# A change to a kernel

A Trainium2 kernel in Tile. Each change is traced through the code before it is run; then its result is given, and at the end why.

## The inputs

From the reference program:

~~~python
D_MODEL = 1024
BATCH = 1
SEQ = 1024
DEPTH = 1
CHUNK = 64
D_MIX = D_MODEL
GM_GROUPS = 8
GM_GROUP_DIM = 64
GM_WIDTH = GM_GROUPS * GM_GROUP_DIM
GM_BLOCK = 128
DN_HEADS = 4
DN_HEAD_DIM = 128
DN_WIDTH = DN_HEADS * DN_HEAD_DIM
DN_CONV = 4
D_IN = 2 * GM_WIDTH + 4 * DN_WIDTH + 2 * DN_HEADS
D_FF = 2816
EPS = 1e-6
kernel_name = "hybrid_gmlp_gated_deltanet_macaron"
_drawn_inputs = setup_inputs
def setup_inputs(seed: int = 0) -> dict:
    key = jax.random.key(seed)
    ks = jax.random.split(key, 24)
    f32 = jnp.float32
    L = DEPTH
    def nrm(k, shape, scale):
        return jax.random.normal(k, shape, f32) * scale
    def gain(k, shape):
        return 1.0 + 0.05 * jax.random.normal(k, shape, f32)
    dt = jnp.exp(jax.random.uniform(ks[13], (L, DN_HEADS), f32, math.log(1e-3), math.log(1e-1)))
    return {
        "x": jax.random.normal(ks[0], (BATCH, SEQ, D_MODEL), f32),
        "ffn1_norm": gain(ks[1], (L, D_MODEL)),
        "ffn1_w_gate": nrm(ks[2], (L, D_MODEL, D_FF), D_MODEL ** -0.5),
        "ffn1_w_up": nrm(ks[3], (L, D_MODEL, D_FF), D_MODEL ** -0.5),
        "ffn1_w_down": nrm(ks[4], (L, D_FF, D_MODEL), D_FF ** -0.5),
        "mix_norm": gain(ks[5], (L, D_MODEL)),
        "w_in": nrm(ks[6], (L, D_MODEL, D_IN), D_MODEL ** -0.5),
        "gm_ln_g": gain(ks[7], (L, GM_WIDTH)),
        "gm_ln_b": nrm(ks[8], (L, GM_WIDTH), 0.02),
        "gm_w_s": nrm(ks[9], (L, GM_GROUPS, GM_BLOCK, GM_BLOCK), GM_BLOCK ** -0.5),
        "gm_b_s": 1.0 + nrm(ks[10], (L, GM_GROUPS, GM_BLOCK), 0.1),
        "dn_conv_w": nrm(ks[11], (L, DN_CONV, 3 * DN_WIDTH), DN_CONV ** -0.5),
        "dn_a_log": jnp.log(jax.random.uniform(ks[12], (L, DN_HEADS), f32, 1.0, 16.0)),
        "dn_dt_bias": dt + jnp.log(-jnp.expm1(-dt)),
        "dn_norm": gain(ks[14], (L, DN_HEAD_DIM)),
        "w_out": nrm(ks[15], (L, D_MIX, D_MODEL), D_MIX ** -0.5),
        "ffn2_norm": gain(ks[16], (L, D_MODEL)),
        "ffn2_w_gate": nrm(ks[17], (L, D_MODEL, D_FF), D_MODEL ** -0.5),
        "ffn2_w_up": nrm(ks[18], (L, D_MODEL, D_FF), D_MODEL ** -0.5),
        "ffn2_w_down": nrm(ks[19], (L, D_FF, D_MODEL), D_FF ** -0.5),
        "final_norm": gain(ks[20], (D_MODEL,)),
    }
def setup_inputs(seed=0):
    import zlib
    import numpy as np
    out = dict(_drawn_inputs(seed))
    spreads = {}
    factors = {'gm_ln_g': 3.557, 'gm_ln_b': 8.0, 'dn_norm': 3.428, 'ffn2_norm': 3.485}
    for name, (base, spread) in spreads.items():
        noise = np.random.default_rng([zlib.crc32(name.encode()), seed]).standard_normal(out[name].shape)
        drawn = base * np.exp(spread * noise) if base else spread * noise
        out[name] = __import__('jax').numpy.asarray(drawn.astype(out[name].dtype))
    for name, factor in factors.items():
        out[name] = (out[name] * factor).astype(out[name].dtype)
    return out
~~~

## The kernel

This version passes the check below. Parts that the changes do not touch are left out, as marked.

~~~python
from types import SimpleNamespace
from functools import partial
from itertools import chain, cycle, islice, zip_longest
from contextlib import ExitStack
import concourse.bass as bass
import concourse.tile as tile
from concourse import mybir
from concourse._compat import with_exitstack
F32 = mybir.dt.float32
F32R = mybir.dt.float32r
AF = mybir.ActivationFunctionType
ALU = mybir.AluOpType
PSUM = bass.MemoryType.PSUM
DRAM = bass.MemoryType.DRAM
P = 128
T = 1024
D = 1024
KC = 8
NCH = 22
HEADS = 4
EPS = 1e-6
C_ID, C_TRI, C_REM, C_ALL, C_ML, C_MA = range(6)
NCONST = 6
@with_exitstack
def block_kernel(ctx: ExitStack, tc, a, out):
    nc = tc.nc
    def pool(stack, name, bufs=1, space=None):
        kw = {} if space is None else {"space": space}
        return stack.enter_context(tc.tile_pool(name=name, bufs=bufs, reuse_waits="tile", **kw))
    cp = pool(ctx, "cp")
# ... lines 31 to 34 left out
    ident = cp.tile([P, P], F32, tag="ident", name="ident")
    half = cp.tile([P, 8], F32, tag="half", name="half")
    nc.vector.memset(half, -0.5)
    def bank(p, tag):
        return p.tile([P, 512], F32, tag=tag, name=tag)
    def mm(*args, **kw):
        nc.tensor.matmul(*args, **kw)
    def mm3(o, lh, ll, rh, rl, first, last, **kw):
        mm(o, lh, rh, start=first, stop=False, **kw)
        mm(o, lh, rl, start=False, stop=False, **kw)
        mm(o, ll, rh, start=False, stop=last, **kw)
    def split(h, l, src):
        nc.scalar.copy(h, src)
        nc.vector.tensor_tensor(l, src, h, op=ALU.subtract)
    def grow(name):
        g = cp.tile([P, D], F32, tag="grow", name="grow")
        nc.scalar.dma_start(g, a[name].to_broadcast([P, D]))
        return g
    def rpow(o, i, w):
        nc.gpsimd.tensor_tensor(o, i, half[:, :w], op=ALU.pow)
    def rstd_of(src, junk, n):
        ms = sm.tile([P, 1], F32, tag="ms", name="ms", bufs=4)
        nc.scalar.activation(junk, src, AF.Square, accum_out=ms)
        rs = sm.tile([P, 1], F32, tag="rs", name="rs", bufs=4)
        nc.vector.tensor_scalar(rs, ms, 1.0 / n, EPS, op0=ALU.mult, op1=ALU.add)
        rpow(rs, rs, 1)
        return rs
    def normed(xt, g, xn, junk=None):
        rs = rstd_of(xt, xn if junk is None else junk, D)
        nc.vector.scalar_tensor_tensor(xn, xt, rs, g, op0=ALU.mult, op1=ALU.mult)
        return xn
    def act_tile(p=ap, tag="actT", name="actT", dt=F32R, **kw):
        return p.tile([P, 2, 4, 512], dt, tag=tag, name=name, **kw)
    def acts():
        return [[act_tile() for _ in range(2)] for _ in range(2)]
    def transposed(pp, blk):
        ps = bank(*pp)
        for i in range(4):
            nc.tensor.transpose(ps[:, i * P:(i + 1) * P], blk(i), ident)
        return ps.rearrange("p (c n) -> p c n", c=4)
    def to_T(pp, blk, tt, dst):
        sl = slice(tt * P, tt * P + P)
        for q in range(2):
            pv = transposed(pp, lambda i: blk(q * 4 + i))
            nc.scalar.copy(dst[q][:, 0, :, sl], pv)
            nc.vector.tensor_tensor(dst[q][:, 1, :, sl], pv, dst[q][:, 0, :, sl], op=ALU.subtract)
    class Combos:
        def __init__(self, g, qp, bp):
            self.g, self.qp, self.bp, self.B, self.f = g, qp, bp, {}, {}
        def put(self, n, i, src, eng):
            if n not in self.B:
                if n in ("T1", "T3", "B21"):
                    self.B[n] = act_tile(self.bp, "cmb", n, bufs=3)
                else:
                    self.B[n] = act_tile(name=n)
            t = self.B[n][:, :, :, i * P:i * P + P]
            nc.scalar.copy(t[:, 0], src)
            eng.tensor_tensor(t[:, 1], src, t[:, 0], op=ALU.subtract)
        def sums(self):
            return [self.qp.tile([P, 2, 512], F32, tag="post", name="f", bufs=4) for _ in range(2)]
        def blocks(self, i, pp, xns, uv, b12=None, late=False, eng=nc.gpsimd):
            def tr(j, q):
                return transposed(pp, lambda c: xns[j][:, (q * 4 + c) * P:(q * 4 + c + 1) * P])
# ... lines 98 to 103 left out
            nc.vector.tensor_tensor(t1, b12p, t3, op=ALU.subtract)
            if b12 is not None:
                for k in range(2):
                    t = b12[k][:, :, :, i % 2 * P:i % 2 * P + P]
# ... lines 108 to 129 left out
        def late(self, i):
            _, _, t2, t4 = self.f[i]
            self.put("T2", i, t2, nc.vector)
            yield
            self.put("T4", i, t4, nc.gpsimd)
            yield
    def together(*parts, n=None):
        for _ in islice(zip_longest(*parts), n):
            pass
    def ffn(cb, wgu, wd, ps, rp, gp, qp, bp, start, load_xts, emit, before={}):
        A, X = (ps[0], "mm"), (ps[1], "ax")
        gu_s = {}
        B = cb.B
        hq = [dr.tile([P, 7, 2, 512], F32, tag=f"hq{i}", name=f"hq{i}") for i in range(6)]
        wq = [dr.tile([P, 4, 2, 512], F32, tag=f"wq{i}", name=f"wq{i}") for i in range(6)]
        hid = {}
        def whole(name):
            return xp.tile([P, 2, 512], F32, tag="x", name=name)
        def gtile(dt, name):
            return gp.tile([P, 2, 512], dt, tag="gsp", name=name, bufs=8)
        def load_gu(c, plain=False):
            raw = []
            for j in range(2):
                r = rp.tile([P, 2, 512], F32, tag="graw", name="graw", bufs=4)
                nc.sync.dma_start(r, wgu[c][:, j * 1024:(j + 1) * 1024].rearrange("p (s n) -> p s n", s=2))
                raw.append(r)
            a11, a12, a21, a22 = raw[0][:, 0], raw[0][:, 1], raw[1][:, 0], raw[1][:, 1]
            def comb(n, u, v, op):
                f = rp.tile([P, 512], F32, tag="sf", name=n, bufs=4)
                nc.gpsimd.tensor_tensor(f, u, v, op=op)
                return f
            def sp(n, src):
                t = gtile(F32R, "g" + n)
                split(t[:, 0], t[:, 1], src)
                return t.rearrange("p s (k n) -> p s k n", k=4)
            g = gu_s[c] = {}
            g["B11"] = sp("a11", a11)
            if plain:
                for n, src in (("a21", a21), ("a12", a12), ("a22", a22)):
                    g[n] = sp(n, src)
                    yield
                return
# ... lines 172 to 188 left out
        def products(p, wt, x, sl, first, last):
            for k in range(4):
                mm3(p, wt[:, 0, k], wt[:, 1, k], x(0, k, sl), x(1, k, sl), first and k == 0, last and k == 3, skip_group_check=True)
# ... lines 192 to 207 left out
        def post(n):
            return qp.tile([P, 2, 512], F32, tag="post", name=n, bufs=4)
# ... lines 210 to 212 left out
            def prod(p, n, first, last):
                products(p, g[n], lambda s, k, sl: B[n][:, s, k, sl], slice(0, 512), first, last)
# ... lines 215 to 234 left out
        def sub(o, u, v, op=ALU.subtract):
            nc.gpsimd.tensor_tensor(o, u, v, op=op)
        def weight_sums(q):
            raw = []
            for j in range(2):
                raw.append(whole("wd"))
                nc.sync.dma_start(raw[j], wd[2 * q + j].rearrange("p (s n) -> p s n", s=2))
            (b11, b12), (b21, b22) = ((r[:, 0], r[:, 1]) for r in raw)
            t12, t34 = whole("t12"), whole("t34")
            sub(t12[:, 0], b12, b11)
# ... lines 245 to 249 left out
        def hidden_sums(q):
            a, b = hid.pop(2 * q), hid.pop(2 * q + 1)
            s12, s34 = whole("s12"), whole("s34")
            h = hq[q // 2][:, :, q % 2]
            nc.sync.dma_start(h[:, 0], a[:, 0])
            nc.sync.dma_start(h[:, 1:3], b)
            sub(s12[:, 0], a[:, 1], b[:, 1], ALU.add)
            sub(s12[:, 1], s12[:, 0], a[:, 0])
            sub(s34[:, 0], a[:, 0], a[:, 1])
            sub(s34[:, 1], b[:, 0], s12[:, 1])
            for i, t in enumerate((s12, s34)):
                nc.sync.dma_start(h[:, 3 + 2 * i:5 + 2 * i], t)
# ... lines 262 to 274 left out
        def accu(t):
            return acc[t // 2][:, t % 2]
        def to_x(t, f):
            def ev(i, p):
                xv = xts[t + i][:, f * 512:f * 512 + 512]
                nc.vector.scalar_tensor_tensor(xv, p, 0.5, xv, op0=ALU.mult, op1=ALU.add)
            return ev
        def new_acc(i, p):
            nc.scalar.copy(accu(i), p)
        def end_acc(i, p):
            nc.vector.tensor_tensor(accu(i), p, accu(i), op=ALU.add)
            nc.scalar.mul(accu(i), accu(i), 0.5)
        def fold(t, f):
            for i in range(4):
                xv = xts[t + i][:, f * 512:f * 512 + 512]
                nc.gpsimd.tensor_tensor(xv, xv, accu(i), op=ALU.add)
        pending = []
        def emitting(t, ev):
            def f(i, p):
                ev(i, p)
                g = emit(t + i, xts[t + i])
                if g is not None:
                    pending.append(g)
            return f
        plan = (
            (0, (0, 0), A, True, False, new_acc, None),
            (4, 1, X, True, True, end_acc, None),
            (1, (1, 0), A, False, True, to_x(0, 0), partial(fold, 4, 1)),
            (3, 0, X, True, False, to_x(4, 1), partial(fold, 0, 1)),
            (5, 2, A, True, False, to_x(4, 1), partial(fold, 4, 0)),
            (6, (1, 1), X, False, True, emitting(0, to_x(0, 1)), None),
            (2, 3, A, False, True, emitting(4, to_x(4, 0)), None),
        )
        def prepare(l, r, u):
# ... lines 309 to 316 left out
            t = bp.tile([P, 2, 2, 2, 512], F32R, tag="cmb", name="unit", bufs=3)
# ... lines 318 to 320 left out
        def mms(p, t, un, first, last):
            u, n = un
            tsl = slice(t * P, t * P + P)
            for j in range(n):
                mm3(p, u[:, 0, 0, j, tsl], u[:, 1, 0, j, tsl], u[:, 0, 1, j], u[:, 1, 1, j],
                    first and j == 0, last and j == n - 1, skip_group_check=True)
        units = [(k, u) for k in range(7) for u in range(6)]
        ahead = []
        def get():
            while units and len(ahead) < 3:
                k, u = units.pop(0)
                ahead.append(prepare(plan[k][0], plan[k][1], u))
            return ahead.pop(0)
        banks = {}
        for k, (_, _, pp, first, last, ev, then) in enumerate(plan):
# ... lines 336 to 339 left out
            for u in range(n):
# ... lines 341 to 347 left out
                if (k, u) == (1, 2):
                    load_xts(xts)
            if then is not None:
                then()
        for f in pending:
# ... lines 353 to 361 left out
        for f in pending:
            f()
    def psums(stack, n):
        return [pool(stack, f"ps{i}", k, PSUM) for i, k in enumerate(n)]
    xdram = a["x"].rearrange("o (t p) d -> o t p d", p=P)[0]
    odram = out.rearrange("o (t p) d -> o t p d", p=P)[0]
    xd = dr.tile([8, P, D], F32, tag="xd", name="xd")
    def load_x(src, ts):
        xs = {}
        for t in ts:
            xs[t] = xp.tile([P, D], F32, tag="x", name="x")
            nc.sync.dma_start(xs[t], src[t])
        return xs
    nc.scalar.dma_start(ident, a["cst"][:, 0:P])
    xs = load_x(xdram, (0, 1))
    g = grow("ffn1_norm")
    xs.update(load_x(xdram, (4, 5)))
    with ExitStack() as f1:
        ps = psums(f1, (4, 4))
        rp = pool(f1, "rp")
        gp = pool(f1, "gp")
        qp = pool(f1, "qp")
        bp = pool(f1, "bp")
        cb = Combos(g, qp, bp)
        def start1(f):
            def xi(i):
                return xs[i], xs[i + 4]
            uv = [cb.sums() for _ in range(2)]
            for j in range(2):
                for i in range(2):
                    normed(xi(i)[j], g, xi(i)[j], uv[i][j])
            def b12():
                return [f.gtile(F32R, "B12").rearrange("p s (k n) -> p s k n", k=2) for _ in range(2)]
            weights = f.load_gu(0, True)
            next(weights)
            b = b12()
            parts = [cb.blocks(i, f.X, xi(i), uv[i], b) for i in range(2)]
            together(*parts, n=2)
            together(*parts, weights, n=2)
            xs.update(load_x(xdram, (2, 3, 6, 7)))
            f.gu_plain(slice(0, 256), b)
            rest = xi(2) + xi(3)
            ms = sm.tile([P, 4], F32, tag="ssk", name="ms4")
            for i, x in enumerate(rest):
                nc.scalar.activation(f.gtile(F32, "junk").rearrange("p s n -> p (s n)"), x, AF.Square, accum_out=ms[:, i:i + 1])
            rs = sm.tile([P, 4], F32, tag="rk", name="rs4")
            nc.vector.tensor_scalar(rs, ms, 1.0 / D, EPS, op0=ALU.mult, op1=ALU.add)
            rpow(rs, rs, 4)
            for i, x in enumerate(rest):
                nc.vector.scalar_tensor_tensor(x, x, rs[:, i:i + 1], g, op0=ALU.mult, op1=ALU.mult)
            together(*parts)
            b = b12()
            parts = [cb.blocks(i, f.X, xi(i), cb.sums(), b, eng=nc.vector) for i in range(2, 4)]
            together(*parts, n=4)
            f.gu_plain(slice(256, 512), b)
            together(*parts)
        st = {}
        def after(xts):
            st["gm"] = grow("mix_norm")
        def load_xts(xts):
            xts.update(load_x(xdram, range(8)))
        def to_mid(t, xt):
            nc.sync.dma_start(xd[t], xt)
            if t == 0:
                st["hT"] = acts()
            xn = gp.tile([P, D], F32, tag="gsp", name="xn", bufs=8)
            normed(xt, st["gm"], xn)
            return lambda: to_T((ps[1], "ax"), lambda c: xn[:, c * P:(c + 1) * P], t % 4, st["hT"][t // 4])
        ffn(cb, a["f1gu"], a["f1wd"], ps, rp, gp, qp, bp, start1, load_xts, to_mid, {2: [after]})
        hT = st["hT"]
    g2 = grow("ffn2_norm")
    with ExitStack() as mid:
        ps_a, ps_s, ps_m = psums(mid, (2, 1, 3))
        wp = pool(mid, "wp")
        ep = pool(mid, "ep")
        ts = pool(mid, "ts")
        up = pool(mid, "up")
        tl = pool(mid, "tl")
        lv = pool(mid, "lv")
        kp = pool(mid, "kp")
        yblk = middle(tc, nc, a, locals())
    with ExitStack() as f2:
        ps = psums(f2, (4, 4))
        bp = pool(f2, "bp")
        rp = pool(f2, "rp")
        gp = pool(f2, "gp")
        qp = pool(f2, "qp")
        order = ((0, 4, 1, 5), (2, 6, 3, 7))
        yT = acts()
        for i in range(2):
            for j, t in enumerate(order[i]):
                to_T((ps[1], "ax"), lambda c: yblk(t, c), j, yT[i])
        xs = load_x(xd, chain(*order))
        def w_out(i):
            for ch in range(4):
                ws = []
                for s in range(2):
                    raw = rp.tile([P, 2, 512], F32, tag="graw", name="graw", bufs=4)
                    nc.sync.dma_start(raw, a["wo"][ch][s].rearrange("p (q n) -> p q n", q=2))
                    for q in range(2):
                        w = gp.tile([P, 2, 512], F32R, tag="gsp", name="wo", bufs=8)
                        split(w[:, 0], w[:, 1], raw[:, q])
                        ws.append(w.rearrange("p s (k n) -> p s k n", k=2))
                yield
                banks = {t: bank(ps[0], "mm")[:, :256] for t in order[i]}
                steps = [(k, t) for k in range(KC // 2) for t in range(4)]
                if (i, ch) == (1, 3):
                    steps.sort(key=lambda s: s[1])
                for q, j in steps:
                    t = order[i][j]
                    for k in (2 * q, 2 * q + 1):
                        w, y = ws[q], yT[i][k // 4][:, :, k % 4, j * P:j * P + P]
                        mm3(banks[t], y[:, 0], y[:, 1], w[:, 0, k % 2], w[:, 1, k % 2], k == 0, k == KC - 1, skip_group_check=True)
                    if k == KC - 1:
                        xv = xs[t][:, ch * 256:ch * 256 + 256]
                        nc.vector.tensor_tensor(xv, xv, banks[t], op=ALU.add)
                yield
        cb = Combos(g2, qp, bp)
        pp = (ps[1], "ax")
        together(w_out(0))
        for t in order[0]:
            nc.sync.dma_start(xd[t], xs[t])
        def b12():
            ts = [gp.tile([P, 2, 512], F32R, tag="gsp", name="B12", bufs=8) for _ in range(2)]
            return [t.rearrange("p s (k n) -> p s k n", k=2) for t in ts]
        second = w_out(1)
        together(second, n=3)
        b = b12()
        for i in range(2):
            xi = xs[i], xs[i + 4]
            uv = cb.sums()
            for x, junk in zip(xi, uv):
                normed(x, g2, x, junk)
            together(cb.blocks(i, pp, xi, uv, b, late=True))
        together(second)
        for t in order[1]:
            nc.sync.dma_start(xd[t], xs[t])
        def start2(f):
            together(f.load_gu(0, True))
            f.gu_plain(slice(0, 256), b)
            xns = {}
            for i in range(2, 4):
                xns[i] = [xp.tile([P, D], F32, tag="x", name="xn") for _ in range(2)]
                for j in range(2):
                    normed(xs[i + 4 * j], g2, xns[i][j])
            c = b12()
            parts = [cb.blocks(2, pp, xns[2], cb.sums(), c)]
            together(*parts, n=4)
            together(cb.late(0), cb.late(1))
            parts.append(cb.blocks(3, pp, xns[3], cb.sums(), c))
            together(parts[1], n=4)
            f.gu_plain(slice(256, 512), c)
            together(*parts)
        st = {}
        def after(xts):
            st["gf"] = grow("final_norm")
        def load_xts(xts):
            xts.update(load_x(xd, range(8)))
        def fin(t, xt):
            o = gp.tile([P, D], F32, tag="gsp", name="o", bufs=8)
            if t < 7:
                normed(xt, st["gf"], o)
                nc.sync.dma_start(odram[t], o)
                return
            halves = slice(0, 512), slice(512, D)
            ms = sm.tile([P, 2], F32, tag="ms2", name="ms2")
            rs = sm.tile([P, 1], F32, tag="rs", name="rs", bufs=4)
            for i, f in enumerate(halves):
                nc.scalar.activation(o[:, f], xt[:, f], AF.Square, accum_out=ms[:, i:i + 1])
            nc.gpsimd.tensor_tensor(rs, ms[:, 0:1], ms[:, 1:2], op=ALU.add)
            nc.gpsimd.tensor_scalar(rs, rs, 1.0 / D, EPS, op0=ALU.mult, op1=ALU.add)
            rpow(rs, rs, 1)
            for f, eng in zip(halves, (nc.sync, nc.scalar)):
                nc.vector.scalar_tensor_tensor(o[:, f], xt[:, f], rs, st["gf"][:, f], op0=ALU.mult, op1=ALU.mult)
                eng.dma_start(odram[t][:, f], o[:, f])
        ffn(cb, a["f2gu"], a["f2wd"], ps, rp, gp, qp, bp, start2, load_xts, fin, {2: [after]})
BL = 32 * P + 32
def full(d, u):
    return d[u * 16:u * 16 + 16].rearrange("(t b) x -> t (b x)", t=4)[:, :P * P].rearrange("t (i n) -> i t n", n=P)
def diag(d):
    return d[:, :32 * P].rearrange("b (r n) -> b r n", n=P)[:, :, :32]
def middle(tc, nc, a, L):
    together = L["together"]
    ts, up, lv, kp, wp, xp, dr, sm, ep, late = (L[n] for n in ("ts", "up", "lv", "kp", "wp", "xp", "dr", "sm", "ep", "tl"))
    ps_m, ps_a, ps_s = L["ps_m"], L["ps_a"], L["ps_s"]
    hT, ident = L["hT"], L["ident"]
    bank, mm, mm3, split, rpow = L["bank"], L["mm"], L["mm3"], L["split"], L["rpow"]
    csa = kp.tile([P, NCONST - 1, P], F32, tag="kst", name="csa", bufs=3)
    nc.scalar.dma_start(csa, a["cst"][:, P:].rearrange("p (c n) -> p c n", n=P))
    def K(i):
        return csa[:, i - 1]
    def rows(name, w):
        t = ts.tile([P, max(w, 16)], F32, tag=name, name=name)[:, :w]
        nc.scalar.dma_start(t, a[name].to_broadcast([P, w]))
        return t
    alog = rows("dn_a_log", HEADS)
    dtb = rows("dn_dt_bias", HEADS)
    dnn = rows("dn_norm", P)
    cw = ts.tile([P, 12, 4], F32, tag="cw", name="cw")
    nc.scalar.dma_start(cw, a["convw"].rearrange("p (b j) -> p b j", b=12))
    turn = chain((0, 0), cycle((1, 0)))
    def load_w(src):
        raw = wp.tile([P, 1152], F32, tag=f"raw{next(turn)}", name="raw")[:, :src.shape[-1]]
        nc.sync.dma_start(raw, src)
        s = wp.tile([P, 2, src.shape[-1]], F32R, tag="wk", name="wk", bufs=4)
        split(s[:, 0], s[:, 1], raw)
        return s
    def token_major(srcs, n, evac, act, tiles=range(8)):
        for _ in token_steps(srcs, n, evac, act, tiles):
            pass
    def token_steps(srcs, n, evac, act, tiles=range(8), part=KC):
        ws = [load_w(s).rearrange("p s (k n) -> p s k n", k=4) for s in srcs]
        for t in tiles:
            h = act[t // 4]
            tsl = slice((t % 4) * P, (t % 4) * P + P)
            ps = bank(ps_m, "mm")
            for k in range(KC):
                w = ws[k // 4]
                mm3(ps[:, :n], h[k // 4][:, 0, k % 4, tsl], h[k // 4][:, 1, k % 4, tsl], w[:, 0, k % 4, :n], w[:, 1, k % 4, :n], k == 0, k == KC - 1)
                if (k + 1) % part == 0 and k < KC - 1:
                    yield
            evac(t, ps)
            yield
    sp = {n: dr.tile([8, P, 512], F32, tag="sp" + n, name="sp" + n) for n in "zvm"}
    def spill(n, ch, eng=None):
        def f(t, ps):
            e = ep.tile([P, 256], F32, tag="ev", name="ev", bufs=2)
            (eng or nc.vector.tensor_copy)(e, ps[:, :256])
            nc.sync.dma_start(sp[n][t][:, ch * 256:ch * 256 + 256], e)
        return f
    ba = ep.tile([P, 8, 8], F32, tag="ba", name="ba")
    def ev_z0(t, ps):
        spill("z", 0)(t, ps)
        nc.vector.tensor_copy(ba[:, t], ps[:, 256:264])
    token_major([a["wz0"][0], a["wz0"][1]], 264, ev_z0, hT)
    def sc(name, n=32):
        return ts.tile([P, n], F32, tag=name, name=name)
    def hv(t):
        return t.rearrange("p (h t) -> p h t", h=HEADS)
    bv = ba[:, :, 0:4].rearrange("p t h -> p h t")
    av = ba[:, :, 4:8].rearrange("p t h -> p h t")
    beta = sc("beta")
    nc.scalar.activation(hv(beta), bv, AF.Sigmoid)
    xa = sc("xa")
    nc.vector.tensor_tensor(hv(xa), av, dtb.unsqueeze(2).to_broadcast([P, HEADS, 8]), op=ALU.add)
    na = sc("na")
    nc.vector.tensor_scalar(na, xa, -1.0, None, op0=ALU.mult)
    nc.vector.tensor_tensor(na, na, xa, op=ALU.min)
    nc.scalar.activation(na, na, AF.Exp)
    nc.scalar.activation(alog, alog, AF.Exp)
    nc.scalar.activation(na, na, AF.Ln, bias=1.0)
    nc.vector.tensor_scalar(xa, xa, 0.0, None, op0=ALU.max)
    nc.vector.tensor_tensor(xa, xa, na, op=ALU.add)
    nc.vector.tensor_scalar(xa, xa, -1.0, None, op0=ALU.mult)
    nc.vector.tensor_tensor(hv(xa), hv(xa), alog.unsqueeze(2).to_broadcast([P, HEADS, 8]), op=ALU.mult)
    psg = bank(ps_a, "ax")
    for i, c in enumerate((C_TRI, C_REM, C_ALL)):
        mm(psg[:, i * 32:(i + 1) * 32], K(c), xa, start=True, stop=True)
    gc = sc("gc")
    nc.vector.tensor_copy(gc, psg[:, 0:32])
    ex = ts.tile([P, 3, 32], F32, tag="ex", name="ex")
    nc.scalar.activation(ex, psg[:, :96].rearrange("p (a b) -> p a b", a=3), AF.Exp)
    psr = bank(ps_a, "ax")
    nc.tensor.transpose(psr[:32, :P], gc, ident)
    gr = ts.tile([32, P], F32, tag="gr", name="gr")
    nc.vector.tensor_copy(gr, psr[:32, :P])
    grd = dr.tile([1, 32 * P], F32, tag="grd", name="grd")
    nc.scalar.dma_start(grd.rearrange("o (r n) -> (o r) n", n=P), gr)
    EL, EA = {}, {}
    def decay(h):
        EL[h], EA[h] = (xp.tile([P, 2, 512], F32, tag="x", name="E") for _ in range(2))
        for hf in range(2):
            cs = slice(h * 8 + hf * 4, h * 8 + hf * 4 + 4)
            grb = lv.tile([P, 512], F32, tag="VT", name="grb", bufs=4)
            nc.sync.dma_start(grb, grd[:, cs.start * P:cs.stop * P].to_broadcast([P, 512]))
            lv_, av_ = v4(EL[h][:, hf]), v4(EA[h][:, hf])
            def mask(i):
                return K(i).unsqueeze(1).to_broadcast([P, 4, P])
            nc.vector.tensor_tensor(av_, v4(grb), b4(gc[:, cs]), op=ALU.subtract)
            eng = nc.vector if hf else nc.gpsimd
            eng.tensor_tensor(lv_, mask(C_ML), v4(grb), op=ALU.subtract)
            eng.tensor_tensor(lv_, lv_, b4(gc[:, cs]), op=ALU.add)
            nc.scalar.activation(lv_, lv_, AF.Exp)
            nc.vector.tensor_tensor(av_, av_, mask(C_MA), op=ALU.add)
            nc.scalar.activation(av_, av_, AF.Exp)
    Zt, Xt = [], []
    for i in range(2):
        Zt.append(late.tile([P, 4, P], F32, tag=f"Z{i}", name=f"Z{i}"))
        Xt.append(late.tile([P, 4, 64], F32, tag=f"X{i}", name=f"X{i}"))
        nc.gpsimd.memset(Zt[i], 0.0)
        nc.gpsimd.memset(Xt[i], 0.0)
    Ld = dr.tile([P, BL], F32, tag="Ld", name="Ld")
    xz_d = [dr.tile([P, 32 * 32], F32, tag=f"xz{i}", name=f"xz{i}") for i in range(2)]
    kst_d = dr.tile([8, P, 3 * 512], F32, tag="kst", name="kst")
    def b4(col):
        return col.unsqueeze(2).to_broadcast([P, 4, P])
    def v4(t):
        return t.rearrange("p (t n) -> p t n", t=4)
    def w4(t):
        return t.rearrange("p (t n) -> p t n", t=4)
    def tl(t):
        return slice(t * P, (t + 1) * P)
    def big(name, bufs=1):
        p = {"VT": lv, "rv": lv, "aT": lv, "u": up}.get(name, late)
        return p.tile([P, 512], F32, tag=name, name=name, bufs=bufs)
    def small(name):
        return sm.tile([P, 4], F32, tag=name, name=name)
    def four(lf, rf, pp=(ps_a, "ax"), w=P):
        ps = bank(*pp)
        for t in range(4):
            mm(ps[:, t * w:t * w + w], lf(t), rf(t), start=True, stop=True)
        return ps
    def fourT(f):
        ps = bank(ps_a, "ax")
        for t in range(4):
            nc.tensor.transpose(ps[:, tl(t)], f(t), ident)
        return ps
    def load_qkv(blk):
        return load_w(a["wqkv"][blk]).rearrange("p s (k n) -> p s k n", k=KC)
    def proj_conv(blk, dsts):
        for _ in proj_steps(blk, load_qkv(blk), dsts):
            pass
    def proj_steps(blk, w, dsts):
        prev = None
        for half in range(2):
            h = hT[half]
            ps = bank(ps_m, "mm")
            for k in range(KC):
                mm3(ps, w[:, 0, k], w[:, 1, k], h[k // 4][:, 0, k % 4], h[k // 4][:, 1, k % 4], k == 0, k == KC - 1)
                if k < KC - 1:
                    yield
            pad = ts.tile([P, 528], F32, tag="pad", name="pad", bufs=2)
            if half == 0:
                nc.gpsimd.memset(pad[:, 0:3], 0.0)
            else:
                nc.gpsimd.tensor_copy(pad[:, 0:3], prev[:, 512:515])
            prev = pad
            nc.scalar.copy(pad[:, 3:515], ps)
            acc = ep.tile([P, 512], F32, tag="acc", name="acc", bufs=2)
            nc.vector.tensor_scalar(acc, pad[:, 0:512], cw[:, blk, 0:1], None, op0=ALU.mult)
            for j in range(1, 4):
                nc.vector.scalar_tensor_tensor(acc, pad[:, j:j + 512], cw[:, blk, j:j + 1], acc, op0=ALU.mult, op1=ALU.add)
            d = dsts[half]
            nc.scalar.activation(d, acc if len(d.shape) == 2 else v4(acc), AF.Silu)
            yield
    def inv_norm(ss, scale, add, name):
        r = small("r" + name)
        nc.vector.tensor_scalar(r, ss, scale, add, op0=ALU.mult, op1=ALU.add)
        rpow(r, r, 4)
        return r
    def keys(h, fill):
        kst = [kp.tile([P, 3, 512], F32, tag="kst", name="kst", bufs=3) for _ in range(2)]
        proj_conv(4 + h, [k[:, 0] for k in kst])
        for _ in range(2):
            next(fill, None)
        for hf in range(2):
            KT, kd, rw = (kst[hf][:, i] for i in range(3))
            cs = slice(h * 8 + hf * 4, h * 8 + hf * 4 + 4)
            kps = fourT(lambda t: KT[:, tl(t)])
            ssk = small("ssk")
            for t in range(4):
                nc.scalar.activation(rw[:, tl(t)], kps[:, tl(t)], AF.Square, accum_out=ssk[:, t:t + 1])
            rk = inv_norm(ssk, 1.0, EPS, "k")
            nc.gpsimd.tensor_tensor(brk[:, cs], beta[:, cs], rk, op=ALU.mult)
            br2, bw = small("br2"), small("bw")
            nc.gpsimd.tensor_tensor(br2, brk[:, cs], rk, op=ALU.mult)
            nc.gpsimd.tensor_tensor(bw, br2, ex[:, 0, cs], op=ALU.mult)
            nc.vector.tensor_tensor(v4(kd), v4(kps), b4(ex[:, 1, cs]), op=ALU.mult)
            nc.vector.tensor_tensor(v4(rw), v4(kps), b4(bw), op=ALU.mult)
            nc.sync.dma_start(kst_d[h * 2 + hf].rearrange("p (a n) -> p a n", a=3), kst[hf])
            gps = four(lambda t: KT[:, tl(t)], lambda t: KT[:, tl(t)], (ps_s, ("sc", "sd")[hf]))
            Lm = big("aT", 2)
            for t in range(4):
                nc.vector.scalar_tensor_tensor(Lm[:, tl(t)], gps[:, tl(t)], br2[:, t:t + 1], EL[h][:, hf, tl(t)], op0=ALU.mult, op1=ALU.mult)
            nc.sync.dma_start(full(Ld, h * 2 + hf), v4(Lm))
    def substitute():
        Lb = xp.tile([P, 32, 32], F32, tag="x", name="Lb")
        nc.sync.dma_start(Lb, diag(Ld))
        X = kp.tile([P, 32, 32], F32, tag="kst", name="X", bufs=3)
        nc.scalar.dma_start(X, a["i32"].to_broadcast([P, 1024]).rearrange("p (r c) -> p r c", r=32))
        tb = big("aT", 2)
        for j in range(31):
            n, w = 31 - j, j + 1
            tv = tb[:, :n * w].rearrange("p (n w) -> p n w", w=w)
            nc.vector.tensor_tensor(tv, Lb[:, j + 1:, j:j + 1].to_broadcast([P, n, w]),
                                    X[:, j:j + 1, :w].to_broadcast([P, n, w]), op=ALU.mult)
            nc.vector.tensor_tensor(X[:, j + 1:, :w], X[:, j + 1:, :w], tv, op=ALU.subtract)
        nc.sync.dma_start(xz_d[0], X.rearrange("p r c -> p (r c)"))
        Z = xp.tile([P, 32, 32], F32, tag="x", name="Zb")
        nc.vector.tensor_copy(Z, X.rearrange("p r c -> p c r"))
        nc.sync.dma_start(xz_d[1], Z.rearrange("p r c -> p (r c)"))
    class Half:
        def __init__(self, h, hf):
            self.h, self.hf, self.n = h, hf, h * 2 + hf
            self.cs = slice(h * 8 + hf * 4, h * 8 + hf * 4 + 4)
            self.Z, self.X = Zt[hf], Xt[hf]
        def load(self):
            n, Z, X = self.n, self.Z, self.X
            self.ks = kp.tile([P, 3, 512], F32, tag="kst", name="ks", bufs=3)
            nc.sync.dma_start(self.ks, kst_d[n].rearrange("p (a n) -> p a n", a=3))
            xd, zd = (d[n * 16:n * 16 + 16].rearrange("(t b) x -> t (b x)", t=4).rearrange("t (p n) -> p t n", n=32) for d in xz_d)
            self.L32 = late.tile([P, 4, 32], F32, tag="L32", name="L32", bufs=2)
            self.L64 = late.tile([P, 4, 64], F32, tag="L64", name="L64", bufs=2)
            for i in (1, 3):
                nc.sync.dma_start(self.L32[B32[i]], full(Ld, n)[B32[i], :, B32[i - 1]])
# ... lines 767 to 771 left out
        def inverse(self):
# ... lines 773 to 785 left out
            for i in (0, 2):
                nc.vector.tensor_scalar(Z[B32[i], :, B32[i + 1]], w4(qp[B32[i], :P]), -1.0, None, op0=ALU.mult)
            yield
            xt = bank(ps_a, "ax")
# ... lines 790 to 799 left out
            for t in range(4):
                mm(qp[LO, t * 64:t * 64 + 64], X[LO, t], Pm[LO, t * 64:t * 64 + 64], start=True, stop=True)
            nc.vector.tensor_scalar(Z[LO, :, HI], w4(qp[LO, :256]), -1.0, None, op0=ALU.mult)
            yield
            wps = four(lambda t: self.ks[:, 2, tl(t)], lambda t: Z[:, t])
            nc.scalar.copy(self.wq[:, :, 0:P], v4(wps))
            yield
        def values(self):
            vps = fourT(lambda t: self.VT[:, tl(t)])
            rv = big("rv", 2)
            nc.vector.tensor_tensor(v4(rv), v4(vps), b4(brk[:, self.cs]), op=ALU.mult)
            yield
            up = four(lambda t: self.Z[:, t], lambda t: rv[:, tl(t)])
            self.u = big("u", 2)
            nc.scalar.copy(self.u, up)
            yield
# ... lines 816 to 828 left out
        def scan(self):
# ... lines 830 to 832 left out
            if hf == 0:
                o_h[h] = xp.tile([P, 8, P], F32, tag="x", name="oh")
                S_h[h] = late.tile([P, P], F32, tag="S", name="S", bufs=2)
                nc.gpsimd.memset(S_h[h], 0.0)
            ov = o_h[h][:, hf * 4:hf * 4 + 4]
            for t in range(4):
                col = h * 8 + hf * 4 + t
                S = S_h[h]
# ... lines 841 to 848 left out
                S_h[h] = late.tile([P, P], F32, tag="S", name="S", bufs=2)
# ... lines 850 to 863 left out
    LO, HI = slice(0, 64), slice(64, P)
# ... lines 865 to 869 left out
    GELU = AF.Gelu_apprx_tanh
    def tm(name, ch, ev):
        w = a[f"w{name}"][ch]
        token_major([w[0], w[1]], 256, ev, hT)
    def gm_consts():
# ... lines 875 to 877 left out
        bs = late.tile([P, 16], F32, tag="bs", name="bs")[:, :8]
# ... lines 879 to 886 left out
    def mix(t, v, gm):
        lng, lnb, bs, wsT = gm
        st = sm.tile([P, 6], F32, tag="bst", name="bst")
        nc.vector.bn_stats(st, v)
        mv = sm.tile([P, 2], F32, tag="bmv", name="bmv")
        nc.vector.bn_aggr(mv, st)
        rs = sm.tile([P, 1], F32, tag="brs", name="brs")
        nc.vector.tensor_scalar(rs, mv[:, 1:2], EPS, None, op0=ALU.add)
        rpow(rs, rs, 1)
        nc.vector.scalar_tensor_tensor(v, v, mv[:, 0:1], lng, op0=ALU.subtract, op1=ALU.mult)
        nc.vector.scalar_tensor_tensor(v, v, rs, lnb, op0=ALU.mult, op1=ALU.add)
    Vt = {}
    def spatial(t, Vs, gm):
        for gh in range(2):
            mp = bank(ps_a, "ax")
            for g in range(4):
                gg = gh * 4 + g
                mm(mp[:, tl(g)], gm[3][gh][:, g], Vs[:, :, gg * 64:gg * 64 + 64], start=True, stop=True)
            nc.vector.tensor_tensor(
                Vs[:, :, gh * 256:gh * 256 + 256].rearrange("p t (g c) -> p g t c", g=4),
                mp.rearrange("p (g t c) -> p g t c", g=4, t=2),
                gm[2][:, gh * 4:gh * 4 + 4].unsqueeze(2).unsqueeze(3).to_broadcast([P, 4, 2, 64]), op=ALU.add)
        nc.sync.dma_start(sp["m"][t - 1:t + 1].rearrange("t p n -> p t n"), Vs)
    def ev_v(gm, later):
        def f(t, ps):
            if t % 2 == 0:
                Vt[t // 2] = kp.tile([P, 2, 512], F32, tag="kst", name="vm", bufs=3)
# ... lines 914 to 924 left out
    def ev_u0(t, ps):
        e = ep.tile([P, 256], F32, tag="ev", name="ev", bufs=2)
        nc.scalar.activation(e, ps[:, :256], GELU)
        m = ep.tile([P, 256], F32, tag="acc", name="m", bufs=2)
        d = sp["m"][t][:, 0:256]
        nc.sync.dma_start(m, d)
        nc.gpsimd.tensor_tensor(m, m, e, op=ALU.mult)
        nc.sync.dma_start(d, m)
    ya = []
    def load_ya():
        y = xp.tile([P, 2, 512], F32, tag="x", name="ya")
        t = 2 * len(ya)
        nc.sync.dma_start(y, sp["m"][t:t + 2].rearrange("t p n -> p t n"))
        ya.append(y)
    def ev_u1(t, ps):
        e = ep.tile([P, 256], F32, tag="ev", name="ev", bufs=2)
        nc.scalar.activation(e, ps[:, :256], GELU)
        y = ya[t // 2][:, t % 2, 256:512]
        nc.gpsimd.tensor_tensor(y, y, e, op=ALU.mult)
    def steps(name, ch, ev, **kw):
        w = a[f"w{name}"][ch]
        return token_steps([w[0], w[1]], 256, ev, hT, **kw)
# ... lines 947 to 958 left out
    H = [[Half(h, hf) for hf in range(2)] for h in range(HEADS)]
    def values_of(h):
        for x in H[h]:
            x.VT = big("VT", 4)
        return [x.VT for x in H[h]]
    def new_wq(x):
        x.wq = xp.tile([P, 4, 256], F32, tag="x", name="wq")
    def queries_of(h):
        return [x.wq[:, :, P:256] for x in H[h]]
    def weave(few, many, gaps):
        for n in gaps:
            yield from islice(many, n)
            yield from islice(few, 1)
        yield from many
        yield from few
    def stage(x, filler, rate):
        due = 0.0
        for _ in x.scan():
            due += rate
            while due >= 1:
                due -= 1
                next(filler, None)
        for _ in filler:
            pass
# ... lines 983 to 998 left out
            def first():
                yield from y.values()
                yield from y.queries()
                yield from nx.inverse()
            def queries():
                for z in (nx, ny):
                    new_wq(z)
                yield from proj_steps(h + 1, wq_, queries_of(h + 1))
            def second():
                yield from ny.inverse()
                yield from nx.values()
                yield from nx.queries()
# ... lines 1011 to 1029 left out
    def blk(t, c):
        if c < 4:
            return ya[t // 2][:, t % 2, c * P:(c + 1) * P]
        return o_h[c - 4][:, t]
    return blk
_OUTS = [((1, 1024, 1024), 'float32')]
def _constants(np):
    i = np.arange(P)
    r, j = i[:, None], i[None, :]
    c = np.zeros((NCONST, P, P), np.float32)
    c[C_ID] = np.eye(P)
    c[C_TRI] = r <= j
    c[C_REM] = r > j
    c[C_ALL] = 1.0
    c[C_ML] = np.where(r > j, 0.0, -1e30)
    c[C_MA] = np.where(r <= j, 0.0, -1e30)
    return np.ascontiguousarray(c.transpose(1, 0, 2).reshape(P, NCONST * P)), np.eye(32, dtype=np.float32).reshape(1, 1024)
def _layout(np, x, ffn1_norm, ffn1_w_gate, ffn1_w_up, ffn1_w_down, mix_norm, w_in, gm_ln_g, gm_ln_b, gm_w_s,
            gm_b_s, dn_conv_w, dn_a_log, dn_dt_bias, dn_norm, w_out, ffn2_norm, ffn2_w_gate, ffn2_w_up,
            ffn2_w_down, final_norm):
    def gu(g, u):
        s = np.stack([g[0], u[0]]).reshape(2, KC, P, NCH, P)
        return s.transpose(3, 2, 0, 1, 4).reshape(NCH, P, 2 * KC * P)
    def tmaj(cols):
        n = cols.shape[1]
        return cols.reshape(2, 4, P, n).transpose(0, 2, 1, 3).reshape(2, P, 4 * n)
    w = w_in[0]
# ... lines 1057 to 1074 left out
def kernel(**inputs):
# ... lines 1076 to 1082 left out
    for name, arr in laid.items():
        arrays[f"in_{name}_dram"] = arr
        args[name] = nc.dram_tensor(f"in_{name}_dram", arr.shape, mybir.dt.from_np(arr.dtype), kind="ExternalInput").ap()
    shape, dtype = _OUTS[0]
    out = nc.dram_tensor("out_0_dram", shape, mybir.dt.from_np(_np.dtype(dtype)), kind="ExternalOutput").ap()
    with _tile.TileContext(nc) as tc:
# ... lines 1089 to 1092 left out
~~~

## The check

Each version is built for the chip and then run in the instruction-level simulator with its race detector on. The run must end, and the outputs must be finite and agree with the reference within bounds. A version can fail by a data race, a semaphore race, a deadlock, NaN or inf, wrong values, a read of memory that it has not written, or a refusal by the build. The simulator fills memory that was never written with NaN and refuses most reads of bytes that still belong to an earlier tile. Tile gives a tile its slot at its first write; tiles of one tag take their slots in the order in which the code first writes them, while other ready work may be reordered; a deadlock over slots is found when the kernel is built. The race detector takes semaphore waits and drains, with what follows from them, as order. Queue order serves between TensorE's matmuls and transposes, except in the row-tile case below; on another engine it does not order a compute instruction's write after an earlier compute instruction's read, whatever the distance. It also counts as data races, when nothing orders them, two engines on one PSUM bank and 32-partition quadrant, reads included; two matmuls from different row tiles of one tiling mode into one bank and quadrant; and two Pool instructions in which different Q7 cores both read or both write the same 16 partitions, the cores being counted from each operand's start partition. A wait on an engine's compute instruction covers its earlier compute instructions. Most reads of SBUF or PSUM bytes last written under another tensor's name are refused, padding included.

## Change 1, to the kernel above

~~~diff
--- before.py
+++ after.py
@@ -559,11 +559,15 @@
     dnn = rows("dn_norm", P)
     cw = ts.tile([P, 12, 4], F32, tag="cw", name="cw")
     nc.scalar.dma_start(cw, a["convw"].rearrange("p (b j) -> p b j", b=12))
+    wp.tile([P, 1152], F32, tag="raw0", name="raw")
     turn = chain((0, 0), cycle((1, 0)))
+    wz = iter([wp.tile([P, 2, 1088], F32R, tag=f"wz{i}", name="wz") for i in range(2)])
     def load_w(src):
         raw = wp.tile([P, 1152], F32, tag=f"raw{next(turn)}", name="raw")[:, :src.shape[-1]]
         nc.sync.dma_start(raw, src)
-        s = wp.tile([P, 2, src.shape[-1]], F32R, tag="wk", name="wk", bufs=4)
+        s = next(wz, None)
+        if s is None:
+            s = wp.tile([P, 2, 1024], F32R, tag="wk", name="wk", bufs=4)
         split(s[:, 0], s[:, 1], raw)
         return s
     def token_major(srcs, n, evac, act, tiles=range(8)):
~~~

### Trace

1. The diff, in order.
 - Hunk line 1: `wp.tile([P, 1152], F32, tag="raw0", name="raw")`, a tile handle that is dropped; it names pool `wp`, tag `raw0`.
 - Hunk line 2: `wz`, an iterator over two F32R tiles `[P, 2, 1088]`, tags `wz0` and `wz1`, one slot each.
 - Hunk line 3: `load_w` takes `s` from `wz` first, and afterwards from `wk` with fixed shape `[P, 2, 1024]`, four slots. No PSUM bank or explicit semaphore is touched.

2. The dropped handle: can it hold the single `raw0` slot and block the first load? A slot is taken at the first write, and nothing writes this handle. The first real `raw0` write is `nc.sync.dma_start(raw, src)`. The handle only registers the tag early, so `raw0`, `wz0`, `wz1` precede `raw1` and `wk`. No cycle follows from it.

3. Who takes the `wz` tiles? Definitions aside, the first executed call is `token_major([a["wz0"][0], a["wz0"][1]], 264, ev_z0, hT)`. Its list comprehension calls `load_w` twice: trip 0 uses `raw0`, `wz0`; trip 1 uses `raw0` again, `wz1`. `turn` begins `chain((0, 0), ...)`, so the second DMA waits for the first split to finish reading `raw0`; that split depends on its own DMA, not on the second. Call 3 gets `raw1` and, since `next(wz, None)` is None, the first `wk` slot. The last call of the kernel follows the same branch.

4. Shapes. `split(s[:, 0], s[:, 1], raw)` needs `s` as wide as `src`. For `wz0`, 1088 = 4 × 272, and the rearrange with `k=4` gives 272 columns, of which `:n` with n = 264 are read. The width of `wz0` is set in `_layout`, partly left out: 264 unpadded columns would give 1056 and a mismatch. The slice `:n` and the 1152-wide raw tile are compatible with padding; the printed lines do not decide. For later calls, `k=4` with 256 columns and `k=KC` with 128 columns both give 1024, the fixed shape. Whether `gm_consts` calls `load_w` is left out.

5. Unwritten bytes: with matching widths, the copy fills `s[:, 0]` and the subtract fills `s[:, 1]` over the full row before any matmul reads them, under the `wz` name. ScalarE and VectorE write F32R into SBUF as before, and TensorE reads it. This closes.

6. Space. Old `wk` was 4 × 8704 = 34816 bytes if the width is 1088. New is 4 × 8192 + 2 × 8704 = 50176, growth 15360. Is there room? Feed-forward phase first: `cmb` 49152, `gsp` 32768, `graw` 16384, `sf` 8192, `post` 16384, together 122880. `hT` needs four `actT` slots, 65536; eight live `x` tiles take 32768; `cp` 4640. The sum is 225824, and it passes.

7. The Trainium skill's SBUF page gives 224 KiB active (229376 bytes) and about 208 KiB after the DMA scratch. The passing sum exceeds 212992, so the scratch is evidently not charged in full here. The limit is then near 229376, and a ninth `x` slot would not fit.

8. Middle phase after the change: `wp` 9216 + 50176 = 59392; `ep` 6400; `ts` about 6592; `up` 4096; printed `tl` tags 10304; `lv` 16384; `kp` 18432. That is 121600; with 4640, 65536 and 32768 it reaches 224544. At most about 4800 bytes remain for `sm` and for tags in left-out lines of `gm_consts`, `inverse`, `queries` and `scan`. The printed tags fit; the total cannot be completed.

9. Reuse and races: `wz0` and `wz1` are never rewritten, so they carry no write-after-read hazard inside the pool. At its base, `raw0` + `wz0` + `wz1` is 22016 bytes, over memory of the closed feed-forward pools; those reuse waits come from tile releases. `wk` now serves two tiles fewer through the same four slots, so slot pressure falls. The matmul loops and PSUM tiles are unchanged.

10. Weighing: no printed line yields a race, deadlock or stale read. The remaining risks are a build refusal from the unseen `wz0` width or from unseen middle-phase tags. The riskiest new access is the split into the 1088-wide `wz0`; on a matching width the full-row copy and subtract close it. The forecast is a pass, with a build refusal as the main alternative.

Verdict before the run: it passes the check (chance of passing: 72 in 100).

### Result

The version passed the check.

## Why change 1 passed

A near version deadlocked:

~~~text
DeadlockException: Deadlock detected!
Tile grow_11332 (needed by I-11333, InstDMACopy from kernel.py::51) is waiting for a slot of tag 'grow' (without tag= or offset=, a tile's tag is its name) of pool 'cp' (bufs=1); all of that tag's slots are held by grow_5202.
Tile raw_6717 (needed by I-6718, InstDMACopy from kernel.py::566) is waiting for a slot of tag 'raw0' of pool 'wp' (bufs=1); all of that tag's slots are held by raw_6436.
Tile wk_6438 (needed by I-6439, InstTensorCopy from kernel.py::47) is waiting for a slot of tag 'wk1' of pool 'wp' (bufs=1); all of that tag's slots are held by wk_5916.
[cut]
~~~

From that version to this one:

~~~diff
--- before.py
+++ after.py
@@ -560,10 +560,13 @@
     cw = ts.tile([P, 12, 4], F32, tag="cw", name="cw")
     nc.scalar.dma_start(cw, a["convw"].rearrange("p (b j) -> p b j", b=12))
+    wp.tile([P, 1152], F32, tag="raw0", name="raw")
     turn = chain((0, 0), cycle((1, 0)))
-    slot = cycle(range(4))
+    wz = iter([wp.tile([P, 2, 1088], F32R, tag=f"wz{i}", name="wz") for i in range(2)])
     def load_w(src):
         raw = wp.tile([P, 1152], F32, tag=f"raw{next(turn)}", name="raw")[:, :src.shape[-1]]
         nc.sync.dma_start(raw, src)
-        s = wp.tile([P, 2, 1088], F32R, tag=f"wk{next(slot)}", name="wk")[:, :, :src.shape[-1]]
+        s = next(wz, None)
+        if s is None:
+            s = wp.tile([P, 2, 1024], F32R, tag="wk", name="wk", bufs=4)
         split(s[:, 0], s[:, 1], raw)
         return s
~~~

The fragile place is the `wk` slots: weight tiles stay live through interleaved projections (`keys` with its `fill`), so they need not be released in the order in which they were loaded.

This version keeps `s = wp.tile([P, 2, 1024], F32R, tag="wk", name="wk", bufs=4)`. One tag shares four slots, and a new tile may take whichever is released first.

The near version used `tag=f"wk{next(slot)}"`, four tags of one slot each. Every load had to wait for the tile of its own tag, whatever the other three slots held. Its message shows this: `wk_6438` waits for `wk1`, held by `wk_5916`. `raw_6717` waits for `raw_6436`, likely because the split that reads `raw_6436` is the one writing `wk_6438`. The last readers of `wk_5916` are likely queued behind work that needs `wk_6438`; the printed message does not name them. The `grow` line is likely a consequence.

The deciding rule, that tiles of one tag share its `bufs` slots, comes from Tile, and the message shows the waiting `wk1` request limited to its own slot. The `wz` tiles are used once each and never rewritten, so they add no wait of this kind. The near version failed in the build, so no program existed; this version on a chip is not run.

The trace in hindsight. The decisive steps are 3 and 9: the first two loads take `wz`, and later loads share "the same four slots". Step 9 does not say why sharing matters: it never considers tiles released out of order, which is what the near version exposed.

Growth is 50176 − 34816 = 15360; the phase sums 225824 and 224544 add up.

Steps 6 to 8 rest on guesses where the `ap`, `xp` and `sm` pools and several tags are left out: the eight `x` slots and the scratch not charged in full are inferred. Step 4's width doubt is settled: the build accepted a 1088-wide split for both `wz` tiles and 1024-wide splits for later loads. The space doubt is settled too.

To carry over. When a change alters how tiles are divided among tags, check whether tiles are released in load order: one tag with four slots accepts any released slot, while four one-slot tags used in rotation each wait for one particular earlier tile.
